# A change to a kernel

A Trainium2 kernel in raw Bass. Each change is traced through the code before it is run; then its result is given, and at the end why.

## The inputs

From the reference program:

~~~python
D_MODEL = 1024
BATCH = 1
SEQ = 512
DEPTH = 1
GRID_W = 64
CTX_LEN = 256
D_MIX = D_MODEL
ML_HEADS = 4
ML_HEAD_DIM = 128
ML_WIDTH = ML_HEADS * ML_HEAD_DIM
HG_HEADS = 4
HG_HEAD_DIM = 128
HG_WIDTH = HG_HEADS * HG_HEAD_DIM
ML_COLS = 4 * ML_WIDTH + 4 * ML_HEADS
HG_COLS = 5 * HG_WIDTH
IN_COLS = ML_COLS + HG_COLS
CONV_W = 3
D_FF = 2816
ML_CHUNK = 64
HG_CHUNK = 32
N_MOD = 6
EPS = 1e-6
F32 = jnp.float32
DEPTH_2 = 2
SB_HEADS = 4
SB_HEAD_DIM = 64
Q_BLOCK = 128
RET_HEADS = 4
RET_QK_DIM = 64
RET_V_DIM = 128
RET_CHUNK = 128
ROPE_BASE = 10000.0
POOL_GROUPS = 4
POOL_GROUP_DIM = 64
POOL_WINDOWS = (2, 4, 8, 16)
N_BRANCHES = 3
SB_W = SB_HEADS * SB_HEAD_DIM
RET_QK_W = RET_HEADS * RET_QK_DIM
RET_V_W = RET_HEADS * RET_V_DIM
POOL_W = POOL_GROUPS * POOL_GROUP_DIM
SPLITS = (SB_W, SB_W, SB_W, RET_QK_W, RET_QK_W, RET_V_W, RET_V_W, POOL_W, N_BRANCHES * D_MODEL)
D_IN = SB_W * 3 + RET_QK_W * 2 + RET_V_W * 2 + POOL_W + N_BRANCHES * D_MODEL
def setup_inputs(seed=0):
    out = dict(first_inputs(seed))
    for name, value in second_inputs(seed + 1).items():
        if name != "x":
            out[name + "_2"] = value
    return out
def setup_inputs(seed=0):
    import zlib
    import numpy as np
    out = dict(_drawn_inputs(seed))
    spreads = {}
    factors = {'mlstm_norm_w': 3.033,
     'hgrn_lb_logits': 8.0,
     'g_ffn1_2': 4.332,
     'pool_scale_2': 23.045,
     'g_ffn2_2': 38.364,
     'g_final_2': 22.72,
     'g_mix_2': 4.499}
    for name, (base, spread) in spreads.items():
        noise = np.random.default_rng([zlib.crc32(name.encode()), seed]).standard_normal(out[name].shape)
        drawn = base * np.exp(spread * noise) if base else spread * noise
        out[name] = __import__('jax').numpy.asarray(drawn.astype(out[name].dtype))
    for name, factor in factors.items():
        out[name] = (out[name] * factor).astype(out[name].dtype)
    return out
~~~

## The kernel

This version passes the check below. Parts that the changes do not touch are left out, as marked.

~~~python
from contextlib import ExitStack
import concourse.bass as bass
import numpy as np
from concourse import mybir
F32 = mybir.dt.float32
F32R = mybir.dt.float32r
U8 = mybir.dt.uint8
ALU = mybir.AluOpType
ACT = mybir.ActivationFunctionType
P = 128
D = 1024
KD = D // P
T = 512
# ... lines 14 to 17 left out
SLAB = 256
SB_HEADS, SB_DIM = 4, 64
RET_HEADS, RET_DIM = 4, 64
TT = T // P
# ... lines 22 to 29 left out
CT = 256
CTT = CT // P
TA = T + CT
TAT = TA // P
GRID = (T // 64, 64)
ML_HEADS, HG_HEADS = 4, 4
HEAD_DIM = 128
HEAD_SCALE = HEAD_DIM ** -0.5
ML_W = ML_HEADS * HEAD_DIM
# ... lines 39 to 59 left out
IN1_P, IN1_USE, IN1_CTX = [], [], []
uses_, ctx_uses_ = [0, 1], [0, 0]
for i_, (name_, _) in enumerate(IN1):
# ... lines 63 to 72 left out
    if i_ == 9:
        ML_USE = uses_[0]
# ... lines 75 to 87 left out
LATC = (slice(CT, TA), slice(0, T))
# ... lines 89 to 93 left out
def build(nc, io):
    with ExitStack() as ctx:
        base = [(nc.sbuf_base + 63) // 64 * 64]
        def place(name, shape, dt, at=None):
            size = int(np.prod(shape[1:])) * (1 if dt == U8 else 4)
            if at is None:
                at = base[0]
                base[0] = (at + size + 63) // 64 * 64
            return nc.alloc_sbuf_tensor_at(name, shape, dt, offset=at)
        def sem(name):
            return ctx.enter_context(nc.semaphore(name))
# ... lines 105 to 113 left out
        TILE = 4 * T
        uh = place("uh", [P, KF, T], F32R)
        ul = place("ul", [P, KF, T], F32R)
        scratch = base[0]
# ... lines 118 to 123 left out
        ident = place("ident", [P, P], F32)
        ones = place("ones", [P, P], F32)
        eps = place("eps", [P, 1], F32)
        col = place("col", [P, N_COL], F32)
        pad_at = (base[0] + 63) // 64 * 64
# ... lines 129 to 136 left out
        lb = place("lb", [P, 2, 4], F32)
# ... lines 138 to 143 stand in the diff
        cl = tile_at("cl", [P, KD, CT], 4, F32R)
        cx = tile_at("cx", [P, KD, CT], 8)
        modrow = [tile_at("modrow0", [2, 2 * D], 14), place("modrow1", [2, (N_MOD - 2) * D], F32, raw_at + 4 * 4 * 8 * SLAB)]
        cstd = tile_at("cstd", [P, CT], 12)
# ... lines 148 to 167 stand in the diff
        ym_l = tile_at("ym_l", [P, 4, T], 40, F32R)
        hq = tile_at("hq", [P, HG_HEADS, T], 8)
        hv = tile_at("hv", [P, TAT, ML_W], 12)
        hz = [tile_at(f"hz{d}", [P, HG_HEADS, TA], 18 + 6 * d) for d in range(2)]
        hg = tile_at("hg", [P, HG_HEADS, T], 0)
# ... lines 173 to 234 left out
        pm = [ctx.enter_context(nc.psum_tensor(f"pm{b}", [P, 2, T], F32)) for b in range(2)]
        pa = [ctx.enter_context(nc.psum_tensor(f"pa{b}", [P, T], F32)) for b in range(4)]
        raw_loaded = [sem("raw_loaded0"), sem("raw_loaded1")]
        hi_done, split_done, slab_used = sem("hi_done"), sem("split_done"), sem("slab_used")
        tick, vtick, stick, atick = sem("pool_tick"), sem("dve_tick"), sem("sync_tick"), sem("act_tick")
        pm_free = [sem("pm_free0"), sem("pm_free1")]
# ... lines 241 to 243 left out
        const_loaded, const_made = sem("const_loaded"), sem("const_made")
        x_loaded, ctx_loaded = sem("x_loaded"), sem("ctx_loaded")
        mod_row, mod_turned = sem("mod_row"), sem("mod_turned")
        mod_loaded, mod_used, mod_in, mod_done, lb_step, lb_exp = (
            [sem(f"mod_loaded{b}") for b in range(6)], sem("mod_used"), sem("mod_in"), sem("mod_done"), sem("lb_step"), sem("lb_exp"))
# ... lines 249 to 259 stand in the diff
        hdb, heab, hkq, ht_ready, ht_copied, hkv_ready, hs_done = (
            sem("hdb"), sem("heab"), sem("hkq"), sem("ht_ready"), sem("ht_copied"), sem("hkv_ready"), sem("hs_done"))
        hd_ready, hd_copied, hy_done, hx_exp, hx_up, hx_lo, ha_ready, ha_copied, ho_ready = (
            sem("hd_ready"), sem("hd_copied"), sem("hy_done"), sem("hx_exp"), sem("hx_up"), sem("hx_lo"), sem("ha_ready"), sem("ha_copied"),
# ... lines 264 to 282 left out
        def cols(name, at, n=1):
            return col[:, COL_AT[name] + at:COL_AT[name] + at + n]
        def mod_col(part, k, ctx_=0):
            return modc[:, KD * part + k, ctx_:ctx_ + 1]
        def live(d, j):
            return slice(P * j, T) if d == 0 else slice(0, P * j + P)
# ... lines 289 to 300 left out
        def mod_columns(bank, n):
            return bank[:, 0:2 * n].rearrange("p (t j) -> p t j", j=2)
        def chunk_blocks(ap, half):
# ... lines 304 to 311 stand in the diff
            return BASE_SLAB + l * (2 * FFN_SLABS + MIX_SLABS) + f * (FFN_SLABS + MIX_SLABS)
# ... lines 313 to 326 left out
        def _(sp):
# ... lines 328 to 346 left out
            for i, (name, c0) in enumerate(IN1):
# ... lines 348 to 351 left out
                if name == "gate":
                    src = io["w_in"][0].rearrange("(h k p) n -> h p k n", p=P, h=2)[i - 6][:, :, c0:c0 + P]
                    dst = raw[i % 2][:].rearrange("p k n -> p (k n)")[:, 0:KD // 2 * P].rearrange("p (k n) -> p k n", n=P)
# ... lines 355 to 432 left out
        @block.gpsimd
# ... lines 434 to 439 stand in the diff
            pool.sem_inc(slab_used, 2)
            def split(idx, b, loaded, n=8 * SLAB):
                pool.wait_ge(raw_loaded[b], 16 * loaded)
                pool.wait_ge(slab_used, idx - 1)
# ... lines 444 to 456 left out
            def mix(l):
# ... lines 458 to 465 left out
                    split(s0 + 13 + 4 * j, 1, n1 + 4 + 4 * j)
# ... lines 467 to 491 stand in the diff
                if n:
# ... lines 493 to 590 left out
        def _(act):
# ... lines 592 to 596 left out
            def norm_h(n, nh, src=x, W=T, hi=hh, shift=None, squares=True):
# ... lines 598 to 601 left out
                for k in range(KD):
                    act.wait_ge(hn_done, 8 * n + k + 1)
                    if shift is None:
# ... lines 605 to 615 stand in the diff
                act_root(act, 0, CT, cstd)
# ... lines 617 to 630 left out
                for i in range(4):
                    p = IN1_P[i]
                    act.wait_ge(slab_used, 2 + i + 1)
                    for t in range(2):
# ... lines 635 to 640 left out
                        if i >= 2:
                            if t == 1:
                                act.wait_ge(cpad_filled, 4 + i - 1)
                            nc.scalar.activation(cpad[t][:, 1:CT + 1], pa[p][:, CT * t:CT * t + CT], ACT.Copy).then_inc(
                                ctx_free[p] if t else cpad_filled, 1)
                    for t in range(2):
# ... lines 647 to 660 stand in the diff
                for g in range(4):
                    d = g // 2
                    dst = (GI, GF)[g % 2][d]
# ... lines 664 to 668 left out
                act.wait_ge(gsel_copied, 8)
                for d in range(2):
                    nc.scalar.activation(GT[d][:], GF[d][:], ACT.Abs).then_inc(gact, 1)
                    act.wait_ge(gact, 3 * d + 1)
# ... lines 673 to 728 stand in the diff
                    nc.scalar.activation(hf[d][:], hf[d][:], ACT.Ln).then_inc(hg_ln, 1)
                for i in range(10, IN1_SLABS):
                    name, e, p = IN1[i][0], i % 2, IN1_P[i]
                    if i == IN1_SLABS - 4:
# ... lines 733 to 739 stand in the diff
                            log_forget(1)
                        nc.scalar.activation(dst[:, 2 * e:2 * e + 2, :], pm[p][:], ACT.Silu).then_inc(pm_free[p], 1)
# ... lines 742 to 767 left out
                for lev in range(LEVELS * HG_N):
# ... lines 769 to 785 left out
# ... lines 786 to 798 stand in the diff
                norm_h(2, 2, shift=lambda k: mod_col(3, k))
                def take_centre(q, b, j):
                    act.wait_ge(slab_used, UP1_AT + 1 + b + 2 * j)
# ... lines 802 to 845 left out
            def mix(l):
# ... lines 847 to 900 left out
                def gate(g, j):
# ... lines 902 to 952 left out
        def dve_down(v, n, s1, add, low=None):
# ... lines 954 to 974 left out
        def dve_norm(v, n, nh, gain, out=None, src=x, W=T, hi=hh, lo=hl, shift=None):
# ... lines 976 to 979 left out
            def scaled(k):
                dst = hn[k % 2][:, 0:W] if out is None else out[:, k, :]
                if out is None and 8 * nh + k >= 2:
                    v.wait_ge(hl_done, 8 * nh + k - 1)
                nc.vector.scalar_tensor_tensor(dst, src[:, k, :], gain(k), (rstd if n else crstd)[:, 0:W], ALU.mult, ALU.mult).then_inc(hn_done, 1)
# ... lines 985 to 999 left out
        def _(v):
# ... lines 1001 to 1019 left out
            def conv_tile(c0, dst, w, taps):
                for n, (tap, view) in enumerate(taps):
                    if n:
                        v.wait_ge(conv_step, c0 + n)
                    if n == 0:
                        nc.vector.tensor_scalar(dst, view, w(tap), 1.0, ALU.mult, ALU.mult).then_inc(conv_step, 1)
                    else:
# ... lines 1027 to 1041 stand in the diff
                    v.wait_ge(pad_filled, i // 2 + 1)
                    if t:
                        v.wait_ge(pm_free[IN1_P[i // 2]], IN1_USE[i // 2] + 1)
# ... lines 1045 to 1054 left out
                for d in range(2):
# ... lines 1056 to 1063 left out
                    nc.vector.tensor_tensor(GI[d][:], GI[d][:], GT[d][:], ALU.subtract).then_inc(gstep, 1)
                    v.wait_ge(gstep, b + 3)
                    nc.vector.tensor_tensor_scan(GF[d][:, way], GI[d][:, way], GI[d][:, way], 0.0, ALU.max, ALU.max).then_inc(gstep, 1)
                    v.wait_ge(gstep, b + 4)
# ... lines 1068 to 1085 stand in the diff
                        pre(s + 1)
# ... lines 1087 to 1126 stand in the diff
            def hgrn():
                last_ctx = max(i for i, c in enumerate(IN1) if c[0] == "hv")
# ... lines 1129 to 1163 left out
                v.wait_ge(slab_used, 2 + IN1_SLABS)
                v.wait_ge(hep_done, 1)
                v.wait_ge(hgmask_loaded, 16)
                def output(h):
# ... lines 1168 to 1174 stand in the diff
# ... lines 1175 to 1333 left out
            def mix(l):
# ... lines 1335 to 1378 left out
                W = PAD + T
# ... lines 1380 to 1472 left out
            return nc.tensor.matmul(out, wl, ah, start=False, stop=stop)
# ... lines 1474 to 1480 stand in the diff
                pe.wait_ge(sq_added, 8 * n + KD)
                nc.tensor.matmul(pa[0][:, 0:W], ones[:], (std if n else cstd)[:, 0:W], start=True, stop=True).then_inc(sq_summed, 1)
# ... lines 1483 to 1591 left out
            def mod_turn(row, bank, n):
# ... lines 1593 to 1601 stand in the diff
                for g in range(4):
                    if g:
                        pe.wait_ge(gsel_copied, 2 * g - 1)
                    nc.tensor.matmul(pa[2][0:4, :], ident[0:16, 4 * g:4 * g + 4], gall[:, 0:T], start=True, stop=True).then_inc(gsel_ready, 1)
# ... lines 1606 to 1611 left out
                for d in range(2):
                    pe.wait_ge(gstep, 6 * d + 3)
                    for t in range(TAT):
                        at = LATC[d].start + P * t if t < TT else CTXC[d].start + P * (t - TT)
# ... lines 1616 to 1623 stand in the diff
                pe.wait_ge(pm_free[1], IN1_USE[5] + 1)
                def scores(s):
                    h, i = s // TAT, s % TAT
                    if s >= 2:
# ... lines 1628 to 1667 stand in the diff
                    pe.wait_ge(ctx_free[p], ctx_uses_[p])
# ... lines 1669 to 1678 left out
                def output(h):
                    n = 2 * h + 1
                    pe.wait_ge(hs_done, 5 * n + 5)
                    pe.wait_ge(ha_copied, LEVELS * (n + 1))
# ... lines 1683 to 1689 stand in the diff
                        nc.tensor.matmul(o, hv[:, c, P * h:P * h + P], ah[h % 2][:, cs], start=True, stop=False)
# ... lines 1691 to 1694 left out
                for lev in range(LEVELS * HG_N):
# ... lines 1696 to 1719 left out
                    if m == 4:
                        pe.wait_ge(ht_copied, 2 * n + 2)
                        for u, c in enumerate(HG_ORDER[d]):
                            o = pm[0][:, 1, P * u:P * u + P] if u < 4 else pa[3][:, P:2 * P]
                            last = nc.tensor.matmul(o, ktok[:, u, :], hv[:, c, P * h:P * h + P], start=True, stop=True)
                        last.then_inc(hkv_ready, 1)
# ... lines 1726 to 1738 stand in the diff
                pe.wait_ge(mod_in, 1)
# ... lines 1740 to 1746 left out
                for i in range(11, IN1_SLABS):
                    in1(i)
                hgrn()
                pe.wait_ge(t_done, 1)
                pe.wait_ge(t_std, 8)
                for i in range(OUT1_SLABS):
                    b = i % 2
                    pe.wait_ge(split_done, OUT1_AT + i + 1)
                    pe.wait_ge(pm_free[b], OUT1_USE + i // 2)
# ... lines 1756 to 1923 left out
def constants():
# ... lines 1925 to 1942 left out
    lg = np.log(1.0 - 2.0 ** (-5.0 - np.arange(RET_HEADS, dtype=np.float64)))
    diff = (np.arange(T)[None, :] - np.arange(P)[:, None]).astype(np.float64)
# ... lines 1945 to 1951 stand in the diff
        for m in range(LEVELS):
            level = (s >> (m + 1) == t >> (m + 1)) & (s >> m & 1 == 0) & (t >> m & 1 == 1)
            queries = np.arange(P) >> m & 1 == 1 - d
# ... lines 1955 to 1960 left out
def packed(g):
    gate = np.zeros((4, P), np.float32)
# ... lines 1963 to 1984 left out
~~~

## The check

Each version is built for the chip and then run in the instruction-level simulator with its race detector on. The run must end, and the outputs must be finite and agree with the reference within bounds. A version can fail by a data race, a semaphore race, a deadlock, NaN or inf, wrong values, a read of memory that it has not written, or a refusal by the build. The simulator fills memory that was never written with NaN and refuses most reads of bytes that still belong to an earlier tile. The race detector takes semaphore waits and drains, with what follows from them, as order. Queue order serves between TensorE's matmuls and transposes, except in the row-tile case below; on another engine it does not order a compute instruction's write after an earlier compute instruction's read, whatever the distance. It also counts as data races, when nothing orders them, two engines on one PSUM bank and 32-partition quadrant, reads included; two matmuls from different row tiles of one tiling mode into one bank and quadrant; and two Pool instructions in which different Q7 cores both read or both write the same 16 partitions, the cores being counted from each operand's start partition. A wait on an engine's compute instruction covers its earlier compute instructions. Most reads of SBUF or PSUM bytes last written under another tensor's name are refused, padding included.

## Change 1, to the kernel above

~~~diff
--- before.py
+++ after.py
@@ -138,6 +138,9 @@
         om = place("om", [P, 2, 4], F32)
         oms = place("oms", [P, 2, 4], F32)
         gcol = place("gcol", [P, 2, TAT, ML_HEADS], F32)
+        VW = HEAD_DIM + 1
+        nought = place("nought", [1, 2 * VW], mybir.dt.bfloat16)
+        emt = place("emt", [P, 2, TT, ML_HEADS], F32)
         def tile_at(name, shape, n, dt=F32):
             return place(name, shape, dt, int(arena + n * TILE))
         ch = tile_at("ch", [P, KD, CT], 0, F32R)
@@ -148,20 +151,24 @@
         crstd = tile_at("crstd", [P, CT], 12.5)
         mq = tile_at("mq", [P, ML_HEADS, T], 8)
         mk = tile_at("mk", [P, ML_HEADS, TA], 12)
-        mv = tile_at("mv", [P, TAT, ML_W], 18)
-        mo = tile_at("mo", [P, ML_HEADS, T], 24)
-        GI = [tile_at(f"gi{d}", [4, TA], 28 + 1.5 * d) for d in range(2)]
-        GF = [tile_at(f"gf{d}", [4, TA], 31 + 1.5 * d) for d in range(2)]
-        GT = [tile_at(f"gt{d}", [4, TA], 34 + 1.5 * d) for d in range(2)]
-        gall = tile_at("gall", [16, TA], 37)
-        wt = [[tile_at(f"wt{d}{b}", [P, T], 38.5 + 2 * d + b) for b in range(2)] for d in range(2)]
-        bsel = tile_at("bsel", [4, ML_HEADS, P], 42.5)
-        mlmask = tile_at("mlmask", [P, 2, P], 43.5)
+        mv = tile_at("mv", [P, TAT, ML_HEADS, VW], 18)
+        mo = tile_at("mo", [P, ML_HEADS, T], 24.0625)
+        GI = [tile_at(f"gi{d}", [4, TA], 28.0625 + 1.5 * d) for d in range(2)]
+        GF = [tile_at(f"gf{d}", [4, TA], 31.0625 + 1.5 * d) for d in range(2)]
+        GT = [tile_at(f"gt{d}", [4, TA], 34.0625 + 1.5 * d) for d in range(2)]
+        gall = tile_at("gall", [16, TA], 37.0625)
+        wt = [[tile_at(f"wt{d}{b}", [P, T], 37.0625 + 2 * d + b) for b in range(2)] for d in range(2)]
+        bsel = tile_at("bsel", [4, ML_HEADS, P], 41.0625)
+        mlmask = tile_at("mlmask", [P, 2, P], 42.0625)
+        nmb = [[tile_at("nmb00", [P, T], 28.0625), tile_at("nmb01", [P, T], 29.0625)], [tile_at("nmb10", [P, T], 30.0625), tile_at("nmb11", [P, T], 34.0625)]]
         aw = [[place(f"aw{d}{b}", [P, T], F32, scratch + (2 * d + b) * TILE) for b in range(2)] for d in range(2)]
-        dnb = [place(f"dnb{d}", [P, T], F32, scratch + (4 + d) * TILE) for d in range(2)]
-        asum = [place(f"asum{d}", [P, T], F32, pad_at + d * TILE) for d in range(2)]
-        nmb = [tile_at(f"nmb{d}", [P, T], 30 + 7 * d) for d in range(2)]
-        dab = [tile_at(f"dab{d}", [P, T], 28 + d) for d in range(2)]
+        mlraw = place("mlraw", [P, 2, TT, VW], F32, pad_at)
+        ysum = place("ysum", [P, TT, HEAD_DIM], F32, scratch + 4 * TILE)
+        ysq = place("ysq", [P, TT, HEAD_DIM], F32, scratch + 5 * TILE)
+        den = place("den", [P, 2, TT], F32)
+        rec = place("rec", [P, 2, TT], F32)
+        yss = place("yss", [P, TT], F32)
+        yrs = place("yrs", [P, TT], F32)
         cacc = [place(f"cacc{t}", [P, TA], F32, scratch + 2 * t * TILE) for t in range(2)]
         cpad = [place(f"cpad{t}", [P, CT + 2], F32, scratch + 4 * TILE + t * (TILE + 64) // 1) for t in range(2)]
         ym_h = tile_at("ym_h", [P, 4, T], 36, F32R)
@@ -249,11 +256,12 @@
         ctx_free = [sem("ctx_free0"), sem("ctx_free1")]
         pad_zeroed, pad_filled, cpad_filled, conv_step, conv_silu = (
             sem("pad_zeroed"), sem("pad_filled"), sem("cpad_filled"), sem("conv_step"), sem("conv_silu"))
-        gsel_ready, gsel_copied, gact, gstep, gdn, gtr, gcol_done = (
-            sem("gsel_ready"), sem("gsel_copied"), sem("gact"), sem("gstep"), sem("gdn"), sem("gtr"), sem("gcol_done"))
-        mb_ready, mb_copied, ms_ready, w_pre, w_exp, a_made, a_masked, a_added, nd_acc, den_ready, den_abs, ml_h = (
-            sem("mb_ready"), sem("mb_copied"), sem("ms_ready"), sem("w_pre"), sem("w_exp"), sem("a_made"), sem("a_masked"), sem("a_added"), sem("nd_acc"), sem("den_ready"),
-            sem("den_abs"), sem("ml_h"))
+        gsel_ready, gsel_copied, gact, gstep, gtr, gcol_done = (
+            sem("gsel_ready"), sem("gsel_copied"), sem("gact"), sem("gstep"), sem("gtr"), sem("gcol_done"))
+        mb_ready, mb_copied, ms_ready, w_pre, w_exp, w_rest, a_made, nd_acc = (
+            sem("mb_ready"), sem("mb_copied"), sem("ms_ready"), sem("w_pre"), sem("w_exp"), sem("w_rest"), sem("a_made"), sem("nd_acc"))
+        ml_den, ml_scaled, ml_sum, ml_sq, ml_ss, ml_rstd, ml_unit, ml_turned, ml_h = (
+            sem("ml_den"), sem("ml_scaled"), sem("ml_sum"), sem("ml_sq"), sem("ml_ss"), sem("ml_rstd"), sem("ml_unit"), sem("ml_turned"), sem("ml_h"))
         t_sq, t_ss, t_std, t_step, t_hi, t_done = sem("t_sq"), sem("t_ss"), sem("t_std"), sem("t_step"), sem("t_hi"), sem("t_done")
         hgmask_loaded, hg_sig, hg_step, hg_ln, hep_done = (
             sem("hgmask_loaded"), sem("hg_sig"), sem("hg_step"), sem("hg_ln"), sem("hep_done"))
@@ -304,8 +312,12 @@
             return ap.rearrange("p (c b w) -> p c b w", c=TT, w=2 * half)
         def query_part(d, half):
             return slice(0, half) if d else slice(half, 2 * half)
-        def head_sq(e, h):
-            return (hz[0] if e else mk)[:, h, 0:T]
+        def head_sq(h):
+            return hz[0][:, h, 0:T]
+        def beside(d, j):
+            return slice(P * j + P, T) if d == 0 else slice(0, P * j)
+        def rests(h, j, d):
+            return 6 * h + sum(1 for j2 in range(TT) for d2 in range(2) if (j2, d2) <= (j, d) and beside(d2, j2).stop > beside(d2, j2).start)
         def halves(ap, w):
             return ap.rearrange("p (n w) -> p n w", w=w)
         def ffn_slab(l, f):
@@ -434,6 +446,8 @@
         def _(pool):
             nc.gpsimd.memset(ones[:], 1.0).then_inc(const_made, 1)
             nc.gpsimd.memset(eps[:], EPS).then_inc(const_made, 1)
+            nc.gpsimd.memset(mv[:, :, :, HEAD_DIM:], 1.0).then_inc(const_made, 1)
+            nc.gpsimd.memset(nought[:], 0.0).then_inc(const_made, 1)
             for b in range(2):
                 nc.gpsimd.memset(pad[b][:], 0.0).then_inc(pad_zeroed, 1)
             pool.sem_inc(split_done, 2)
@@ -467,25 +481,8 @@
                 with pool.Fori(0, 2) as j:
                     split(s0 + 26 + 2 * j, 0, n0 + 9 + j)
                     split(s0 + 27 + 2 * j, 1, n1 + 17 + j)
-            def denominators():
-                for h in range(ML_HEADS):
-                    for i in range(1, TAT):
-                        for d in range(2):
-                            s, n = TAT * h + i, 10 * h + 2 * (i - 1) + d
-                            if i == 1:
-                                pool.wait_ge(a_made, 2 * s + d + 1)
-                                if h:
-                                    pool.wait_ge(den_ready, 2 * h - 1 + d)
-                                nc.gpsimd.tensor_tensor(asum[d][:], aw[d][(s - 1) % 2][:], aw[d][s % 2][:], ALU.add).then_inc(a_added, 1)
-                            else:
-                                pool.wait_ge(a_masked, 8 * h + 2 * (i - 2) + d + 1)
-                                pool.wait_ge(a_added, n - 1)
-                                c = live(d, i - 2)
-                                nc.gpsimd.tensor_tensor(asum[d][:, c], asum[d][:, c], aw[d][s % 2][:, c], ALU.add).then_inc(a_added, 1)
             pool.wait_ge(mod_used, MOD_FIRST)
             for i, (name, _) in enumerate(IN1):
-                if i == 12:
-                    denominators()
                 split(2 + i, i % 2, i // 2 + 1, KD // 2 * P if name == "gate" else 8 * SLAB)
             def chunk_end(n):
                 h, d = n // 2, n % 2
@@ -605,11 +602,11 @@
                         nc.scalar.activation(hi[:, k, :], hn[k % 2][:, 0:W], ACT.Copy).then_inc(hh_done, 1)
                     else:
                         nc.scalar.activation(hi[:, k, :], hn[k % 2][:, 0:W], ACT.Identity, bias=shift(k)).then_inc(hh_done, 1)
-            def head_square(e, h, y4):
-                nc.scalar.activation(head_sq(e, h), y4[:, h, :], ACT.Square).then_inc(t_sq, 1)
-            def head_root(e, h, bank):
-                act.wait_ge(t_ss, 4 * e + h + 1)
-                nc.scalar.activation(head_sq(e, h), bank, ACT.Sqrt, bias=eps[:], scale=1.0 / HEAD_DIM).then_inc(t_std, 1)
+            def head_square(h, y4):
+                nc.scalar.activation(head_sq(h), y4[:, h, :], ACT.Square).then_inc(t_sq, 1)
+            def head_root(h, bank):
+                act.wait_ge(t_ss, h + 1)
+                nc.scalar.activation(head_sq(h), bank, ACT.Sqrt, bias=eps[:], scale=1.0 / HEAD_DIM).then_inc(t_std, 1)
             def first():
                 act.wait_ge(ctx_loaded, 16)
                 act_squares(act, 0, cx, CT)
@@ -647,14 +644,21 @@
                         act.wait_ge(conv_step, CONV_AT[2 * i + t + 1])
                         dst, w = (mq[:, 2 * i + t, :], T) if i < 2 else (mk[:, 2 * i + t - 4, :], TA)
                         nc.scalar.activation(dst, cacc[t][:, 0:w], ACT.Silu).then_inc(conv_silu, 1)
-                def tokens(i, dst, e):
+                def tokens(i, lat, ctx_):
                     p = IN1_P[i]
                     act.wait_ge(slab_used, 2 + i + 1)
-                    c = slice(SLAB * e, SLAB * e + SLAB)
-                    nc.scalar.activation(dst[:, 0:TT, c], pm[p][:].rearrange("p a (b c) -> p (a b) c", b=2), ACT.Copy).then_inc(pm_free[p], 1)
-                    nc.scalar.activation(dst[:, TT:TAT, c], pa[p][:].rearrange("p (b c) -> p b c", b=2), ACT.Copy).then_inc(ctx_free[p], 1)
+                    nc.scalar.activation(lat, pm[p][:].rearrange("p a (b c) -> p (a b) c", b=2), ACT.Copy).then_inc(pm_free[p], 1)
+                    nc.scalar.activation(ctx_, pa[p][:].rearrange("p (b c) -> p b c", b=2), ACT.Copy).then_inc(ctx_free[p], 1)
+                def values(i, e):
+                    p = IN1_P[i]
+                    act.wait_ge(slab_used, 2 + i + 1)
+                    hs = slice(2 * e, 2 * e + 2)
+                    nc.scalar.activation(mv[:, 0:TT, hs, 0:HEAD_DIM], pm[p][:].rearrange("p a (b h c) -> p (a b) h c", b=2, h=2), ACT.Copy).then_inc(
+                        pm_free[p], 1)
+                    nc.scalar.activation(mv[:, TT:TAT, hs, 0:HEAD_DIM], pa[p][:].rearrange("p (b h c) -> p b h c", b=2, h=2), ACT.Copy).then_inc(
+                        ctx_free[p], 1)
                 for e in range(2):
-                    tokens(4 + e, mv, e)
+                    values(4 + e, e)
                 act.wait_ge(slab_used, 2 + 8)
                 nc.scalar.activation(gall[:, 0:T], pm[0][0:16, 0, :], ACT.Copy).then_inc(pm_free[0], 1)
                 nc.scalar.activation(gall[:, T:TA], pa[0][0:16, 0:CT], ACT.Copy).then_inc(ctx_free[0], 1)
@@ -673,56 +677,76 @@
                     nc.scalar.activation(GT[d][:], GT[d][:], ACT.Exp, scale=-1.0).then_inc(gact, 1)
                     act.wait_ge(gact, 3 * d + 2)
                     nc.scalar.activation(GT[d][:], GT[d][:], ACT.Ln, bias=1.0).then_inc(gact, 1)
-                for d in range(2):
-                    act.wait_ge(gstep, 6 * d + 6)
-                    nc.scalar.activation(GT[d][:, LATC[d]], GT[d][:, LATC[d]], ACT.Exp, scale=-1.0).then_inc(gdn, 1)
                 act.wait_ge(gtr, 1)
                 nc.scalar.activation(gcol[:], pa[2][:, 0:2 * TAT * ML_HEADS].rearrange("p (d t h) -> p d t h", d=2, h=ML_HEADS),
                                      ACT.Copy).then_inc(gcol_done, 1)
+                act.wait_ge(gtr, 2)
+                nc.scalar.activation(emt[:], pa[3][:, 0:2 * TT * ML_HEADS].rearrange("p (d t h) -> p d t h", d=2, h=ML_HEADS),
+                                     ACT.Exp, scale=-1.0).then_inc(gcol_done, 1)
                 for e in range(2):
                     p = IN1_P[8 + e]
                     act.wait_ge(slab_used, 2 + 8 + e + 1)
                     nc.scalar.activation(mo[:, 2 * e:2 * e + 2, :], pm[p][:], ACT.Sigmoid).then_inc(pm_free[p], 1)
-                act.wait_ge(gcol_done, 1)
+                nc.scalar.preload_act_table_set("natural_log_exp_and_others")
+                def maxima(h):
+                    for d in range(2):
+                        act.wait_ge(mb_ready, 2 * h + d + 1)
+                        if h >= 2:
+                            act.wait_ge(w_exp, 12 * (h - 1))
+                            act.wait_ge(w_rest, 6 * (h - 1))
+                            act.wait_ge(w_pre, 8 * (h - 1))
+                        nc.scalar.activation(nmb[h % 2][d][:], pa[2 + d][:], ACT.Copy).then_inc(mb_copied, 1)
+                def weights(h, i):
+                    s = TAT * h + i
+                    for d in range(2):
+                        r, w, n = 2 * s + d, wt[d][s % 2], nmb[h % 2][d]
+                        act.wait_ge(mb_copied, 2 * h + d + 1)
+                        if s >= 2:
+                            act.wait_ge(a_made, r - 3)
+                        if i < 2:
+                            nc.scalar.activation(w[:], n[:], ACT.Exp, scale=-1.0, bias=gcol[:, d, TT + i, h:h + 1]).then_inc(w_exp, 1)
+                            continue
+                        j = i - 2
+                        c, dg = beside(d, j), slice(P * j, P * j + P)
+                        if c.stop > c.start:
+                            nc.scalar.activation(w[:, c], n[:, c], ACT.Exp, scale=-1.0, bias=gcol[:, d, j, h:h + 1]).then_inc(w_rest, 1)
+                        act.wait_ge(w_pre, 8 * h + 2 * j + d + 1)
+                        nc.scalar.activation(w[:, dg], w[:, dg], ACT.Exp, scale=-1.0).then_inc(w_exp, 1)
+                def taken(h):
+                    for d in range(2):
+                        act.wait_ge(nd_acc, 12 * h + 10 + d + 1)
+                        if h:
+                            act.wait_ge(ml_sum, TT * h)
+                        nc.scalar.activation(mlraw[:, d].rearrange("p (a b) c -> p a (b c)", b=2), pm[d][:, :, 0:2 * VW], ACT.Copy).then_inc(pm_free[d], 1)
+                def scaled(h):
+                    act.wait_ge(ml_den, 3 * h + 3)
+                    if h:
+                        act.wait_ge(ml_turned, h)
+                    for t in range(TT):
+                        nc.scalar.activation(ysum[:, t, :], mlraw[:, 0, t, 0:HEAD_DIM], ACT.Copy, scale=rec[:, 0, t:t + 1]).then_inc(ml_scaled, 1)
+                def squared(h):
+                    act.wait_ge(ml_sum, TT * h + TT)
+                    if h:
+                        act.wait_ge(ml_ss, h)
+                    nc.scalar.activation(ysq[:], ysum[:], ACT.Square).then_inc(ml_sq, 1)
+                def rooted(h):
+                    act.wait_ge(ml_ss, h + 1)
+                    if h:
+                        act.wait_ge(ml_unit, h)
+                    nc.scalar.activation(yrs[:], yss[:], ACT.Ln, bias=eps[:], scale=1.0 / HEAD_DIM).then_inc(ml_rstd, 1)
+                    act.wait_ge(ml_rstd, 2 * h + 1)
+                    nc.scalar.activation(yrs[:], yrs[:], ACT.Exp, scale=-0.5).then_inc(ml_rstd, 1)
+                act.wait_ge(gcol_done, 2)
+                maxima(0)
                 for h in range(ML_HEADS):
-                    for d in range(2):
-                        n = 2 * h + d
-                        act.wait_ge(mb_ready, 2 * n + 1)
-                        if h:
-                            act.wait_ge(ml_h, 5 * (n - 2) + 1)
-                        nc.scalar.activation(dnb[d][:], pa[2 + d][:], ACT.Copy).then_inc(mb_copied, 1)
-                        act.wait_ge(mb_ready, 2 * n + 2)
-                        if h:
-                            act.wait_ge(w_exp, 12 * h - 1 + d)
-                            act.wait_ge(w_pre, 8 * h - 1 + d)
-                        nc.scalar.activation(nmb[d][:], pa[2 + d][:], ACT.Copy).then_inc(mb_copied, 1)
                     for i in range(TAT):
-                        s = TAT * h + i
-                        for d in range(2):
-                            n, r = 2 * h + d, 2 * s + d
-                            if i < 2:
-                                act.wait_ge(mb_copied, 2 * n + 2)
-                                if r >= 4:
-                                    act.wait_ge(a_made, r - 3)
-                                nc.scalar.activation(wt[d][s % 2][:], nmb[d][:], ACT.Exp, scale=-1.0,
-                                                     bias=gcol[:, d, TT + i, h:h + 1]).then_inc(w_exp, 1)
-                            else:
-                                act.wait_ge(w_pre, 8 * h + 2 * (i - 2) + d + 1)
-                                c = live(d, i - 2)
-                                nc.scalar.activation(wt[d][s % 2][:, c], wt[d][s % 2][:, c], ACT.Exp, scale=-1.0).then_inc(w_exp, 1)
-                        if h and i == 1:
-                            act.wait_ge(ml_h, 10 * h)
-                            head_square(0, h - 1, mq)
-                        if h and i == 4:
-                            head_root(0, h - 1, pa[2][:])
-                    for d in range(2):
-                        act.wait_ge(den_ready, 2 * h + d + 1)
-                        if h:
-                            act.wait_ge(ml_h, 5 * (2 * h - 2 + d) + 5)
-                        nc.scalar.activation(dab[d][:], pm[d][:, 1, :], ACT.Abs).then_inc(den_abs, 1)
-                act.wait_ge(ml_h, 5 * 2 * ML_HEADS)
-                head_square(0, ML_HEADS - 1, mq)
-                head_root(0, ML_HEADS - 1, pa[2][:])
+                        weights(h, i)
+                        if h and i < 4:
+                            (taken, scaled, squared, rooted)[i](h - 1)
+                        if i == 4 and h + 1 < ML_HEADS:
+                            maxima(h + 1)
+                for step in (taken, scaled, squared, rooted):
+                    step(ML_HEADS - 1)
                 act.wait_ge(t_done, 1)
                 def log_forget(d):
                     act.wait_ge(hg_step, 2 + 19 * d + 8)
@@ -733,7 +757,8 @@
                         log_forget(0)
                     act.wait_ge(slab_used, 2 + i + 1)
                     if name == "hv":
-                        tokens(i, hv, e)
+                        c = slice(SLAB * e, SLAB * e + SLAB)
+                        tokens(i, hv[:, 0:TT, c], hv[:, TT:TAT, c])
                     elif name in ("hq", "hg"):
                         dst = hq if name == "hq" else hg
                         if i == IN1_SLABS - 2:
@@ -786,13 +811,13 @@
                     h = n // 2
                     if h and n % 2 == 0 and m == 4:
                         act.wait_ge(pm_free[0], HG_USE + h)
-                        head_square(1, h - 1, hq)
+                        head_square(h - 1, hq)
                     if h and n % 2 == 1 and m == 0:
-                        head_root(1, h - 1, pm[0][:, 0, :])
+                        head_root(h - 1, pm[0][:, 0, :])
                 mod_rest(HG_N - 1)
                 act.wait_ge(pm_free[0], OUT1_USE)
-                head_square(1, HG_HEADS - 1, hq)
-                head_root(1, HG_HEADS - 1, pm[0][:, 0, :])
+                head_square(HG_HEADS - 1, hq)
+                head_root(HG_HEADS - 1, pm[0][:, 0, :])
                 act.wait_ge(x_mixed, OUT1_SLABS)
                 for p in range(2):
                     act.wait_ge(pm_free[p], UP1_USE)
@@ -1027,15 +1052,14 @@
                         nc.vector.scalar_tensor_tensor(dst, view, w(tap), dst, ALU.mult, ALU.add).then_inc(conv_step, 1)
             def windows(src):
                 return [(3 * dy + dx, src[:, dy:dy + GRID[0], dx:dx + GRID[1]]) for dy in range(3) for dx in range(3)]
-            def head_norm(e, h, y4, gate, norm):
-                g = 4 * e + h
-                v.wait_ge(t_std, g + 1)
-                nc.vector.reciprocal(head_sq(e, h), head_sq(e, h)).then_inc(t_step, 1)
-                v.wait_ge(t_step, 3 * g + 1)
-                nc.vector.scalar_tensor_tensor(y4[:, h, :], y4[:, h, :], cols(norm, h), head_sq(e, h), ALU.mult, ALU.mult).then_inc(t_step, 1)
-                v.wait_ge(t_step, 3 * g + 2)
+            def head_norm(h, y4, gate, norm):
+                v.wait_ge(t_std, h + 1)
+                nc.vector.reciprocal(head_sq(h), head_sq(h)).then_inc(t_step, 1)
+                v.wait_ge(t_step, 3 * h + 1)
+                nc.vector.scalar_tensor_tensor(y4[:, h, :], y4[:, h, :], cols(norm, h), head_sq(h), ALU.mult, ALU.mult).then_inc(t_step, 1)
+                v.wait_ge(t_step, 3 * h + 2)
                 nc.vector.tensor_tensor(y4[:, h, :], y4[:, h, :], gate[:, h, :], ALU.mult).then_inc(t_step, 1)
-                v.wait_ge(t_step, 3 * g + 3)
+                v.wait_ge(t_step, 3 * h + 3)
             def mlstm():
                 for i in range(8):
                     t, c0 = i % 2, CONV_AT[i]
@@ -1068,18 +1092,45 @@
                     nc.vector.tensor_tensor(GT[d][:], GT[d][:], GF[d][:], ALU.add).then_inc(gstep, 1)
                     v.wait_ge(gstep, b + 5)
                     nc.vector.tensor_scalar_max(GT[d][:], GT[d][:], -80.0).then_inc(gstep, 1)
-                v.wait_ge(gcol_done, 1)
+                v.wait_ge(gcol_done, 2)
                 def pre(s):
-                    h, i = s // TAT, s % TAT
-                    if i < 2:
+                    h, j = s // TAT, s % TAT - 2
+                    if j < 0:
                         return
+                    dg = slice(P * j, P * j + P)
                     for d in range(2):
-                        n, r = 2 * h + d, 2 * s + d
-                        v.wait_ge(mb_copied, 2 * n + 2)
-                        v.wait_ge(a_made, r - 3)
-                        c = live(d, i - 2)
-                        nc.vector.tensor_scalar(wt[d][s % 2][:, c], nmb[d][:, c], gcol[:, d, i - 2, h:h + 1], 0.0,
-                                                ALU.subtract, ALU.max).then_inc(w_pre, 1)
+                        v.wait_ge(mb_copied, 2 * h + d + 1)
+                        v.wait_ge(a_made, 2 * s + d - 3)
+                        nc.vector.scalar_tensor_tensor(wt[d][s % 2][:, dg], nmb[h % 2][d][:, dg], gcol[:, d, j, h:h + 1], mlmask[:, d, :],
+                                                       ALU.subtract, ALU.max).then_inc(w_pre, 1)
+                def denominator(h):
+                    for d in range(2):
+                        v.wait_ge(pm_free[d], ML_USE + h + 1)
+                    if h:
+                        v.wait_ge(ml_sum, TT * h)
+                    nd = mlraw[:, :, :, HEAD_DIM]
+                    nc.vector.scalar_tensor_tensor(den[:], nd, -1.0, nd, ALU.mult, ALU.max).then_inc(ml_den, 1)
+                    v.wait_ge(ml_den, 3 * h + 1)
+                    nc.vector.tensor_tensor(den[:], den[:], emt[:, :, :, h], ALU.max).then_inc(ml_den, 1)
+                    v.wait_ge(ml_den, 3 * h + 2)
+                    nc.vector.reciprocal(rec[:], den[:]).then_inc(ml_den, 1)
+                def both(h):
+                    for t in range(TT):
+                        v.wait_ge(ml_scaled, TT * h + t + 1)
+                        nc.vector.scalar_tensor_tensor(ysum[:, t, :], mlraw[:, 1, t, 0:HEAD_DIM], rec[:, 1, t:t + 1], ysum[:, t, :], ALU.mult, ALU.add).then_inc(
+                            ml_sum, 1)
+                def sums(h):
+                    v.wait_ge(ml_sq, h + 1)
+                    if h:
+                        v.wait_ge(ml_rstd, 2 * h)
+                    nc.vector.tensor_reduce(yss[:], ysq[:], mybir.AxisListType.X, ALU.add).then_inc(ml_ss, 1)
+                def unit(h):
+                    v.wait_ge(ml_rstd, 2 * h + 2)
+                    nc.vector.tensor_tensor(ysum[:], ysum[:], yrs[:].rearrange("p (t o) -> p t o", o=1).to_broadcast([P, TT, HEAD_DIM]), ALU.mult).then_inc(
+                        ml_unit, 1)
+                def gated_head(h):
+                    v.wait_ge(ml_turned, h + 1)
+                    nc.vector.scalar_tensor_tensor(mq[:, h, :], pa[2][:], cols("ml_norm", h), mo[:, h, :], ALU.mult, ALU.mult).then_inc(ml_h, 1)
                 for s in range(TAT * ML_HEADS):
                     h, i = s // TAT, s % TAT
                     if s + 1 < TAT * ML_HEADS:
@@ -1087,40 +1138,23 @@
                     for d in range(2):
                         r = 2 * s + d
                         v.wait_ge(ms_ready, s + 1)
-                        v.wait_ge(w_exp, r + 1)
+                        if i < 2:
+                            v.wait_ge(w_exp, r + 1)
+                            c = slice(0, T)
+                        else:
+                            v.wait_ge(w_exp, r + 1)
+                            v.wait_ge(w_rest, rests(h, i - 2, d))
+                            c = live(d, i - 2)
                         if s >= 2:
                             v.wait_ge(nd_acc, r - 3)
-                            h2, i2 = (s - 2) // TAT, (s - 2) % TAT
-                            v.wait_ge(a_added, 10 * h2 + 2 * max(i2 - 1, 0) + d + 1)
-                        c = slice(0, T) if i < 2 else live(d, i - 2)
-                        a = aw[d][s % 2]
-                        nc.vector.scalar_tensor_tensor(a[:, c], pa[s % 2][:, c], HEAD_SCALE, wt[d][s % 2][:, c], ALU.mult, ALU.mult).then_inc(a_made, 1)
-                        if i >= 2:
-                            v.wait_ge(a_made, r + 1)
-                            dg = slice(P * (i - 2), P * (i - 1))
-                            nc.vector.tensor_tensor(a[:, dg], a[:, dg], mlmask[:, d, :], ALU.mult).then_inc(a_masked, 1)
-                    if h and i == 4:
-                        head_norm(0, h - 1, mq, mo, "ml_norm")
-                    if i == TAT - 1:
-                        for d in range(2):
-                            n = 2 * h + d
-                            b = 5 * n
-                            v.wait_ge(den_abs, n + 1)
-                            v.wait_ge(nd_acc, 12 * h + 10 + d + 1)
-                            v.wait_ge(mb_copied, 2 * n + 1)
-                            nc.vector.tensor_tensor(dab[d][:], dab[d][:], dnb[d][:], ALU.max).then_inc(ml_h, 1)
-                            v.wait_ge(ml_h, b + 1)
-                            nc.vector.reciprocal(dab[d][:], dab[d][:]).then_inc(ml_h, 1)
-                            v.wait_ge(ml_h, b + 2)
-                            dst = dab[d][:] if d else mq[:, h, :]
-                            nc.vector.tensor_tensor(dst, pm[d][:, 0, :], dab[d][:], ALU.mult).then_inc(pm_free[d], 1)
-                            v.wait_ge(pm_free[d], ML_USE + h + 1)
-                            v.sem_inc(ml_h, 2)
-                            if d:
-                                nc.vector.tensor_tensor(mq[:, h, :], mq[:, h, :], dab[d][:], ALU.add).then_inc(ml_h, 1)
-                            else:
-                                v.sem_inc(ml_h, 1)
-                head_norm(0, ML_HEADS - 1, mq, mo, "ml_norm")
+                        nc.vector.scalar_tensor_tensor(aw[d][s % 2][:, c], pa[s % 2][:, c], HEAD_SCALE, wt[d][s % 2][:, c], ALU.mult, ALU.mult).then_inc(a_made, 1)
+                    if h and i < 4:
+                        (denominator, both, sums, unit)[i](h - 1)
+                    if h and i == 5:
+                        gated_head(h - 1)
+                for step in (denominator, both, sums, unit, gated_head):
+                    step(ML_HEADS - 1)
+                v.wait_ge(ml_h, ML_HEADS)
                 nc.vector.tensor_copy(ym_h[:], mq[:]).then_inc(t_hi, 1)
                 v.wait_ge(t_hi, 1)
                 nc.vector.tensor_tensor(ym_l[:], mq[:], ym_h[:].bitcast(F32), ALU.subtract).then_inc(t_done, 1)
@@ -1168,7 +1202,7 @@
                     v.wait_ge(ho_ready, h + 1)
                     nc.vector.tensor_copy(hq[:, h, :], pm[0][:, 0, :]).then_inc(pm_free[0], 1)
                 def hgrn_norm(h):
-                    head_norm(1, h, hq, hg, "hg_norm")
+                    head_norm(h, hq, hg, "hg_norm")
                     nc.vector.tensor_copy(yh_h[:, h, 0:T], hq[:, h, :]).then_inc(t_hi, 1)
                     v.wait_ge(t_hi, h + 2)
                     nc.vector.tensor_tensor(yh_l[:, h, 0:T], hq[:, h, :], yh_h[:, h, 0:T].bitcast(F32), ALU.subtract).then_inc(t_done, 1)
@@ -1474,7 +1508,7 @@
         @block.tensor
         def _(pe):
             pe.wait_ge(const_loaded, 16 * 4)
-            pe.wait_ge(const_made, 2)
+            pe.wait_ge(const_made, 4)
             def norm(n, W=T):
                 if n:
                     pe.wait_ge(std_done, n)
@@ -1593,9 +1627,9 @@
                 for t in range(n):
                     last = nc.tensor.transpose(bank[:, 2 * t:2 * t + 2], row[:, P * t:P * t + P], ident[0:2, 0:2])
                 last.then_inc(mod_turned, 1)
-            def head_sum(e, h, bank):
-                pe.wait_ge(t_sq, 4 * e + h + 1)
-                nc.tensor.matmul(bank, ones[:], head_sq(e, h), start=True, stop=True).then_inc(t_ss, 1)
+            def head_sum(h, bank):
+                pe.wait_ge(t_sq, h + 1)
+                nc.tensor.matmul(bank, ones[:], head_sq(h), start=True, stop=True).then_inc(t_ss, 1)
             def mlstm():
                 pe.wait_ge(pm_free[0], IN1_USE[6] + 1)
                 pe.wait_ge(ctx_free[0], IN1_CTX[6] + 1)
@@ -1616,8 +1650,13 @@
                         o = (d * TAT + t) * ML_HEADS
                         last = nc.tensor.transpose(pa[2][:, o:o + ML_HEADS], GI[d][:, at:at + P], ident[0:4, 0:4])
                 last.then_inc(gtr, 1)
-                pe.wait_ge(gcol_done, 1)
-                pe.wait_ge(gdn, 2)
+                for d in range(2):
+                    pe.wait_ge(gstep, 6 * d + 6)
+                    for t in range(TT):
+                        o = (d * TT + t) * ML_HEADS
+                        last = nc.tensor.transpose(pa[3][:, o:o + ML_HEADS], GT[d][:, LATC[d].start + P * t:LATC[d].start + P * t + P], ident[0:4, 0:4])
+                last.then_inc(gtr, 1)
+                pe.wait_ge(gcol_done, 2)
                 pe.wait_ge(conv_silu, 8)
                 pe.wait_ge(ctx_free[0], IN1_CTX[6] + 1)
                 pe.wait_ge(ctx_free[1], IN1_CTX[5] + 1)
@@ -1628,40 +1667,48 @@
                         pe.wait_ge(a_made, 2 * s - 2)
                     at = T + P * i if i < 2 else P * (i - 2)
                     nc.tensor.matmul(pa[s % 2][:], mk[:, h, at:at + P], mq[:, h, :], start=True, stop=True).then_inc(ms_ready, 1)
+                def maxima(h):
+                    for d in range(2):
+                        if h >= 1:
+                            pe.wait_ge(mb_copied, 2 * h + d - 1)
+                        if h >= 3:
+                            pe.wait_ge(ml_h, h - 2)
+                        nc.tensor.matmul(pa[2 + d][:], bsel[:, h, :], GF[d][:, LATC[d]], start=True, stop=True).then_inc(mb_ready, 1)
+                def turned(h):
+                    pe.wait_ge(ml_unit, h + 1)
+                    pe.wait_ge(mb_copied, 2 * min(h + 2, ML_HEADS - 1) + 1)
+                    if h:
+                        pe.wait_ge(ml_h, h)
+                    for t in range(TT):
+                        last = nc.tensor.transpose(pa[2][:, P * t:P * t + P], ysum[:, t, :], ident[:])
+                    last.then_inc(ml_turned, 1)
+                maxima(0)
                 scores(0)
                 for h in range(ML_HEADS):
-                    for d in range(2):
-                        n = 2 * h + d
-                        if h:
-                            pe.wait_ge(mb_copied, 2 * n - 2)
-                        if h >= 2:
-                            pe.wait_ge(t_std, h - 1)
-                        nc.tensor.matmul(pa[2 + d][:], bsel[:, h, :], GT[d][:, LATC[d]], start=True, stop=True).then_inc(mb_ready, 1)
-                        pe.wait_ge(mb_copied, 2 * n + 1)
-                        nc.tensor.matmul(pa[2 + d][:], bsel[:, h, :], GF[d][:, LATC[d]], start=True, stop=True).then_inc(mb_ready, 1)
                     for i in range(TAT):
                         s = TAT * h + i
                         if s + 1 < TAT * ML_HEADS:
                             scores(s + 1)
                         for d in range(2):
-                            r = 2 * s + d
                             if i == 0:
                                 pe.wait_ge(pm_free[d], ML_USE + h)
-                            if i < 2:
-                                pe.wait_ge(a_made, r + 1)
-                                c, st_ = slice(0, T), TT + i
-                            else:
-                                pe.wait_ge(a_masked, 8 * h + 2 * (i - 2) + d + 1)
-                                c, st_ = live(d, i - 2), i - 2
-                            a = aw[d][s % 2][:, c]
-                            nc.tensor.matmul(pm[d][:, 0, c], mv[:, st_, P * h:P * h + P], a, start=i == 0, stop=i == TAT - 1).then_inc(nd_acc, 1)
-                        if h and i == 3:
-                            head_sum(0, h - 1, pa[2][:])
-                    for d in range(2):
-                        pe.wait_ge(a_added, 10 * h + 8 + d + 1)
-                        nc.tensor.matmul(pm[d][:, 1, :], ones[:], asum[d][:], start=True, stop=True).then_inc(den_ready, 1)
+                                for b in range(2):
+                                    nc.tensor.matmul(pm[d][:, b, 0:2 * VW], nought[:, 0:P], nought[:], start=True, stop=False)
+                            pe.wait_ge(a_made, 2 * s + d + 1)
+                            st_ = TT + i if i < 2 else i - 2
+                            for t in range(TT):
+                                if i >= 2 and (t < i - 2 if d == 0 else t > i - 2):
+                                    continue
+                                end = t % 2 == 1 and i == (2 + t if d == 0 else TAT - 1)
+                                last = nc.tensor.matmul(pm[d][:, t // 2, VW * (t % 2):VW * (t % 2) + VW], aw[d][s % 2][:, P * t:P * t + P], mv[:, st_, h, :],
+                                                        start=False, stop=end)
+                            last.then_inc(nd_acc, 1)
+                        if i == 3 and h + 1 < ML_HEADS:
+                            maxima(h + 1)
+                        if h and i == 5:
+                            turned(h - 1)
                 in1(10)
-                head_sum(0, ML_HEADS - 1, pa[2][:])
+                turned(ML_HEADS - 1)
             def hgrn():
                 for p in range(2):
                     pe.wait_ge(pm_free[p], HG_USE)
@@ -1683,7 +1730,7 @@
                     pe.wait_ge(hkq, 2 * n + 2)
                     if h:
                         pe.wait_ge(pm_free[0], HG_USE + h)
-                        pe.wait_ge(t_std, 4 + h)
+                        pe.wait_ge(t_std, h)
                     for c in range(TT):
                         cs = slice(P * c, P * c + P)
                         o = pm[0][:, 0, cs]
@@ -1726,13 +1773,13 @@
                     if d == 1 and m == 5 and h + 1 < HG_HEADS:
                         diagonal(h + 1)
                     if h and d == 0 and m == 5:
-                        head_sum(1, h - 1, pm[0][:, 0, :])
+                        head_sum(h - 1, pm[0][:, 0, :])
                     for _ in range(MOD_REST[m]):
                         next(rest)
                 output(HG_HEADS - 1)
                 pe.wait_ge(mod_row, 2 + HG_N)
                 mod_turn(modrow[1], pm[1][:, 0, :], MOD_TILES - MOD_TILES1)
-                head_sum(1, HG_HEADS - 1, pm[0][:, 0, :])
+                head_sum(HG_HEADS - 1, pm[0][:, 0, :])
             def first():
                 norm(0, CT)
                 norm(1)
@@ -1945,7 +1992,7 @@
     dec = np.where(diff[:, None, :] >= 0, np.exp(np.maximum(diff, 0)[:, None, :] * lg[None, :, None]), 0.0)
     c["c_decay"] = np.ascontiguousarray(dec.astype(f))
     c["c_bsel"] = np.ascontiguousarray(np.repeat(np.eye(ML_HEADS, dtype=f)[:, :, None], P, 2))
-    c["c_mlmask"] = np.ascontiguousarray(np.stack([(i <= j), (i >= j)], 1).astype(f))
+    c["c_mlmask"] = np.ascontiguousarray(np.where(np.stack([(i <= j), (i >= j)], 1), 0.0, 1e30).astype(f))
     levels = []
     for d in range(2):
         s, t = (i, j) if d == 0 else (j, i)
~~~

### Trace

1. Hunks in order.
   - Allocation: VW=129; new `nought` (bf16), `emt`, `den`, `rec`, `yss`, `yrs`, `mlraw`, `ysum`, `ysq`. `mv` gains a ones column; `mo`, `GI`, `GF`, `GT`, `gall`, `wt`, `bsel`, `mlmask` move; `nmb` becomes 2 by 2; `dnb`, `asum`, `dab` go.
   - Semaphores: `gdn`, `a_masked`, `a_added`, `den_ready`, `den_abs` go; `w_rest` and nine `ml_*` names enter.
   - Helpers: `head_sq(h)` loses `e`; `beside` and `rests` are added.
   - Pool: two more memsets on `const_made`; `denominators` removed.
   - ACT: head helpers lose `e`; `values`, `maxima`, `weights`, `taken`, `scaled`, `squared`, `rooted` are added; the mLSTM calls of `head_square`/`head_root` go.
   - DVE: `head_norm(h)` waits `t_std` h+1; `pre` on the diagonal only; new denominator, norm and gating steps.
   - PE: `const_made` 4; GT transposes into `pa[3]`; token-major accumulation in `pm[d]`; `turned`; mLSTM `head_sum` calls go; `output` waits `t_std` h.
   - Constants: `c_mlmask` becomes 0 or 1e30.

2. Layout. TILE is 2048 bytes. `mv` takes 6·4·129·4 = 12384 bytes, 6.047 tiles from 18, ending at 24.047, below `mo` at 24.0625. `gall` at 37.0625 now lies under `wt[0][0]` and half of `wt[0][1]`. Is `gall` still read when `wt` is written? ACT passes `act.wait_ge(gsel_copied, 8)` and later `gcol_done` 2 before `weights`, and the selects that read `gall` precede those copies. Both `wt` slots of each direction are written whole at i=0 and i=1. Closed.

3. `nmb[0]` covers 28.0625–30.0625 (`gi0` and part of `gi1`), `nmb10` the rest of `gi1` to 31.0625, `nmb11` the start of `gt0`. `GF` stays intact at 31.0625–34.0625, which `maxima` still needs. The first copy follows `mb_ready` 1, and PE reached it after waiting `gstep` 12 and `gcol_done` 2, so the scans and both sets of transposes are over. Closed.

4. Accumulation groups. For each head, PE issues `nc.tensor.matmul(pm[d][:, b, 0:2 * VW], nought[:, 0:P], nought[:], start=True, stop=False)` once per bank, so the bits are set over 258 columns with zeros, and later `start=False` matmuls add. The Trainium skill's PSUM page warns that a second `first_mm` in an open bank clears the other group's bits; here each bank has one start for both 129-column groups. d=0: bank 0 ends at i=3, t=1, bank 1 at i=5, t=3. d=1: both end at i=5. No write to a bank follows its stop. `nought` and the ones column are written before PE via `const_made` 4.

5. Weights. At j=0, d=0, `beside` is 128..512 and `live` is 0..512: the diagonal from DVE plus the rest from ACT. At j=0, d=1 `beside` is empty and `live` is 0..128. At j=3 d=0 is empty and d=1 is 0..384. `rests` totals 6 per head, the number of `w_rest` increments. The diagonal max with 1e30 gives exp(-1e30)=0 off the mask, otherwise max(n-g, 0) as before. Closed.

6. Could the mLSTM pipeline itself lock? At h=1: PE i=3 issues `maxima(2)`, needing `mb_copied` 3 and 4, available from h=0's `maxima(1)`. ACT i=4 copies it after `w_exp` 12, `w_rest` 6, `w_pre` 8, all of head 0. At i=5 `turned(0)` needs `ml_unit` 1 and `mb_copied` 5, the latter being head 2's d=0 copy, just made. `gated_head(0)` then gives `ml_h` 1, which `maxima(3)` needs at h=2. The last `turned(3)` needs `mb_copied` 7 and `ml_h` 3. `pm_free[d]` still rises once per head, through `taken`. No cycle here.

7. Reuse of the norm buffers. `scaled(h)` overwrites `ysum` after `ml_turned` h; `squared` overwrites `ysq` after `ml_ss` h; `rooted` overwrites `yrs` after `ml_unit` h; `sums` overwrites `yss` after `ml_rstd` 2h; `denominator` and `taken` wait `ml_sum` 4h, which follows the ACT reads of `rec` and `mlraw`. Ordered.

8. Operands. ACT reads PSUM and writes SBUF. The DVE instructions have at most one PSUM input (`gated_head` reads `pa[2]`, with the scalar and `mo` in SBUF). Pool touches only SBUF. Matmul output widths are 258 and 129, inside one bank. Nothing here is refused by a stated rule.

9. Now the shared head-norm semaphores. Before, `head_root(e, h, bank)` ran four times for e=0 and four for e=1, so `t_std` ended at 8. After it, `nc.scalar.activation(head_sq(h), bank, ACT.Sqrt, ...).then_inc(t_std, 1)` is called only for the HGRN heads: h=0, 1, 2 in the `lev` loop and `head_root(HG_HEADS - 1, pm[0][:, 0, :])`. The total is 4. The mLSTM root counts on `ml_rstd` instead.

10. Which waits on `t_std` remain? `head_norm` waits h+1, at most 4: fine. `output` waits `pe.wait_ge(t_std, h)`, at most 3: fine. `maxima` waits `ml_h` now. But after `hgrn()` PE's `first` keeps, unaltered by any hunk, `pe.wait_ge(t_done, 1)` and then `pe.wait_ge(t_std, 8)` ahead of `for i in range(OUT1_SLABS):`.

11. Can something else bring `t_std` from 4 to 8? ACT after its fourth root goes to `act.wait_ge(x_mixed, OUT1_SLABS)`, which by its name and count follows the out-projection whose matmuls stand behind PE's wait. The lines that raise `x_mixed` are left out. Any later `head_root` call on ACT would stand behind this point in its queue, and the old total of 8 was exactly the eight printed calls. So PE stays at 4 of 8, and ACT waits for work that PE never issues. This is followed to a failure.

12. Other counts lowered with `e`: `t_sq` h+1, `t_ss` h+1 and `t_step` 3h+1..3 agree with four HGRN heads starting from zero. `t_hi` and `t_done` are raised once in mLSTM as before, so `t_hi` h+2 stands. Only the wait for 8 was left behind.

13. Weighing: memory reuse, accumulation and the new norm chain close. Nothing found comes earlier than the stale threshold, which is certain on every schedule. The forecast is a hang at PE's `pe.wait_ge(t_std, 8)` before the first out-projection, with the semaphore stopped at 4.

Verdict before the run: it deadlocks (chance of passing: 3 in 100).

### Result

The version deadlocked.

~~~text
DeadlockException: Deadlock detected!
simulate(): machine quiescent with 14 timeline(s) still parked — deadlock:
  The program has branches, so an instruction said to be still to come may never run.
  Core 0: PE is stuck at I-10404 (EventSemaphore, just before kernel.py:1505): t_std (Sem169) is 4 and must be >= 8. Everything found on this core that adds to it has run; ACT I-2807 (Activation, kernel.py:609) is the last in program order.
  Core 0: ACT is stuck at I-2810 (EventSemaphore, just before kernel.py:568): x_mixed (Sem194) is 0 and must be >= 4. DVE I-5299 (Ten
~~~

## Trying a fix

Steps 9 to 11 found this fault: the message's `t_std` at 4 against 8 is PE's stale wait after `hgrn()`, and ACT's `x_mixed` at 0 of 4 is its consequence. The repair must supply the new total, 4; no other printed wait keeps the old count.

~~~diff
--- before.py
+++ after.py
@@ -1796,5 +1796,5 @@
                 hgrn()
                 pe.wait_ge(t_done, 1)
-                pe.wait_ge(t_std, 8)
+                pe.wait_ge(t_std, HG_HEADS)
                 for i in range(OUT1_SLABS):
                     b = i % 2
~~~

`HG_HEADS` is 4, the count the four roots reach, and the fourth root is also ACT's last read of `pm[0][:, 0, :]`, so the wait still protects that bank before the out-projection. The risk is in what the hang hid: the values, left-out waits on counters that lost the mLSTM share, and second-layer reuse of moved bytes. The printed counts and the arithmetic hold, so a pass is likely. Chance of passing: 90 in 100.

The patched version passed the check.

The run confirms the new total and shows no second fault; the patched version was not run on a chip. The patch cures the fault, adds no order, and gives up nothing of the change. The try called ACT's stall on `x_mixed` a consequence as fact, though the lines that raise it are left out; the run bears it out.

## Why change 1 failed

A wait for more than the sum of all increments never ends; the rule comes from the code and the simulator's message. A chip would hang as well, since the Trainium skill's page on debugging hangs names an unsatisfiable semaphore wait as a cause (not run). Before the change, the four mLSTM calls of `head_root` supplied the other half of the count and protected the line.

The trace in hindsight. The forecast was right, and by the real cause: steps 9 to 11 decided it. Step 11 leaned on `x_mixed` by its name and count, its increments being left out; the message supports it, and the patched version, which differs only in PE's threshold, ran to its end.

One statement is false, without bearing on the verdict: step 1 says that "nine `ml_*` names enter", but `ml_h` was declared before the change too, so eight enter. Step 4 holds on recount: for d=0 `end` falls at i == 2 + t, and for d=1, at i=5, the t=0 matmul precedes t=1 and t=2 precedes t=3, so no write to a bank follows its stop.

To carry over. When a change takes some callers off a helper that increments a semaphore, recount the increments that remain and check every wait on that semaphore, including absolute thresholds in code that no hunk touches.
